# A change to a kernel

A Trainium2 kernel in raw Bass. Each change is traced through the code before it is run; then its result is given, and at the end why.

## The inputs

From the reference program:

~~~python
D_MODEL = 1024
BATCH = 1
SEQ = 256
DEPTH = 1
CTX_LEN = 256
GRID_W = 64
EPS = 1e-6
N_MOD = 6
GDN_HEADS = 8
GDN_HEAD_DIM = 128
GDN_WIDTH = GDN_HEADS * GDN_HEAD_DIM
GDN_CHUNK = 64
CONV_SIZE = 3
GLA_HEADS = 4
GLA_KEY_DIM = D_MODEL // 2
GLA_VALUE_DIM = D_MODEL
GLA_DK = GLA_KEY_DIM // GLA_HEADS
GLA_DV = GLA_VALUE_DIM // GLA_HEADS
GLA_GATE_RANK = 16
GLA_GATE_NORMALIZER = 16.0
GLA_CHUNK = 64
N_EXPERTS = 32
TOP_K = 4
D_EXPERT = D_MODEL
SWIGLU_LIMIT = 7.0
SWIGLU_ALPHA = 1.702
MOE_BLOCK = 128
IN_SPLITS = (GDN_WIDTH, GDN_WIDTH, GDN_WIDTH, GDN_WIDTH, 2 * GDN_HEADS, 2 * GDN_HEADS,
             GLA_KEY_DIM, GLA_KEY_DIM, GLA_VALUE_DIM, GLA_VALUE_DIM, 2 * GLA_GATE_RANK, 2 * D_MODEL)
D_IN = 4 * GDN_WIDTH + 4 * GDN_HEADS + 2 * GLA_KEY_DIM + 2 * GLA_VALUE_DIM + 2 * GLA_GATE_RANK + 2 * D_MODEL
F32 = jnp.float32
_first_inputs = first_inputs
_narrow_inputs = first_inputs
DEPTH_2 = 2
N_META = 16
A_HEAD_DIM = 64
A_W = D_MODEL // 2
IDX_HEADS = 8
def setup_inputs(seed=0):
    out = dict(first_inputs(seed))
    for name, value in second_inputs(seed + 1).items():
        if name != "x":
            out[name + "_2"] = value
    return out
def setup_inputs(seed=0):
    import zlib
    import numpy as np
    out = dict(_drawn_inputs(seed))
    spreads = {}
    factors = {'diff_lambda_2': 4.054}
    for name, (base, spread) in spreads.items():
        noise = np.random.default_rng([zlib.crc32(name.encode()), seed]).standard_normal(out[name].shape)
        drawn = base * np.exp(spread * noise) if base else spread * noise
        out[name] = jnp.asarray(drawn.astype(out[name].dtype))
    for name, factor in factors.items():
        out[name] = (out[name] * factor).astype(out[name].dtype)
    return out
~~~

## The kernel

This version passes the check below. Parts that the changes do not touch are left out, as marked.

~~~python
import contextlib
import math
import concourse.bass as bass
import numpy as np
from concourse import mybir
from concourse.alu_op_type import AluOpType as ALU
F32 = mybir.dt.float32
FR = mybir.dt.float32r
U32 = mybir.dt.uint32
ACT = mybir.ActivationFunctionType
AX = mybir.AxisListType
P = 128
D = 1024
KT = D // P
CTX, LAT = 256, 256
# ... lines 16 to 24 left out
E_N = 32
# ... lines 26 to 37 left out
SLOTS = 64
K_ID, K_ONE, K_BLK = 0, 128, 256
K_INC = 384
K_ROT = K_INC + 2 * P
K_STRICT = K_ROT + P
# ... lines 43 to 110 left out
    def wait(self, n=None):
# ... lines 112 to 118 left out
def stage(nc, names, held=()):
    with contextlib.ExitStack() as ctx:
        sems = [ctx.enter_context(nc.semaphore(n)) for n in names.split()]
        with nc.Block(no_gpsimd_drain=True) as block:
            yield (block, *sems)
        with nc.Block(no_gpsimd_drain=True) as block:
            every = [*sems, *held]
            @block.vector
            def _(dve):
                for s in every[0::4]:
                    dve.sem_clear(s)
            @block.scalar
            def _(act):
                for s in every[1::4]:
                    act.sem_clear(s)
            @block.tensor
            def _(pe):
                for s in every[2::4]:
                    pe.sem_clear(s)
            @block.sync
            def _(sp):
                for s in every[3::4]:
                    sp.sem_clear(s)
# ... lines 142 to 159 left out
def rsqrt_stage(nc, tag, ps, src, tiles, n, width, ones, sq, rinv, mean_of, eps=EPS):
# ... lines 161 to 179 left out
def both_types(ctx, nc, name, shape):
    with nc.sbuf_tensor(name, shape, F32) as plain:
        pass
    return plain, ctx.enter_context(nc.sbuf_tensor(f"{name}_r", shape, FR))
class Split:
    def __init__(self, raw, lo, hi, xs):
        self.raw, self.lo, self.hi, self.xs = raw, lo, hi, xs
    @classmethod
    def alloc(cls, ctx, nc, name, n):
        raw, lo = both_types(ctx, nc, f"{name}_raw", [P, KT, 8 * P])
        hi = ctx.enter_context(nc.sbuf_tensor(f"{name}_hi", [P, RING_HI, 8 * P], FR))
        xs = ctx.enter_context(nc.sbuf_tensor(f"{name}_xs", [P, RING_HI, 2, n], FR))
        return cls(raw, lo, [hi[:, i, :] for i in range(RING_HI)], xs)
def split_project(nc, tag, ps, buf, wview, blocks, tiles, rhs, n, evac):
    cols = tiles * P
    raw, lo, hi, xs = buf.raw, buf.lo, buf.hi, buf.xs
    loads = " ".join(f"{tag}_load{k}" for k in range(KT))
    with stage(nc, f"{tag}_used {tag}_mm {tag}_out {tag}_hi {tag}_lo {loads}") as (block, used, done, taken, his, los, *loaded):
        @block.sync
        def _(sp):
            with sp.Fori(0, blocks) as b:
                for k in range(KT):
                    sp.wait_ge(used, b * KT + (k + 1))
                    sp.dma_start(raw[:, k, :cols], wview(b, k)).then_inc(loaded[k], 16)
        @block.scalar
        def _(act):
            with act.Fori(0, blocks) as b:
                for k in range(KT):
                    act.wait_ge(loaded[k], b * 16 + 16)
                    act.wait_ge(used, b * KT + (k + 1 + KT - RING_HI))
                    act.activation(xs[:, k % RING_HI, 0, :n], rhs(b, k), ACT.Copy).then_inc(his, 1)
                    act.activation(hi[k % RING_HI][:, :cols], raw[:, k, :cols], ACT.Copy).then_inc(his, 1)
        @block.tensor
        def _(pe):
            pe.sem_inc(used, KT)
            with pe.Fori(0, blocks) as b:
                for k in range(KT):
                    pe.wait_ge(los, b * 2 * KT + 2 * (k + 1))
# ... lines 218 to 233 left out
        def _(dve):
            def rest(b, k):
                dve.wait_ge(his, b * 2 * KT + 2 * (k + 1))
                dve.tensor_tensor(xs[:, k % RING_HI, 1, :n], rhs(b, k), xs[:, k % RING_HI, 0, :n].bitcast(F32),
                                  ALU.subtract).then_inc(los, 1)
                dve.tensor_tensor(lo[:, k, :cols], raw[:, k, :cols], hi[k % RING_HI][:, :cols].bitcast(F32),
                                  ALU.subtract).then_inc(los, 1)
# ... lines 241 to 257 left out
RING_HI = 4
AHEAD = 2
def at(x, i):
    return x[:, bass.ds(i, 1)].squeeze(1)
def build(nc, a, out):
    with contextlib.ExitStack() as ctx:
        def sb(name, shape, c=ctx, dt=F32):
            return c.enter_context(nc.sbuf_tensor(name, shape, dt))
# ... lines 266 to 272 stand in the diff
        wba_in = ctx.enter_context(nc.semaphore("wba_in"))
        ident, ones = con[:, K_ID:K_ID + P], con[:, K_ONE:K_ONE + P]
        with contextlib.ExitStack() as mix:
            hT = sb("hT", [P, KT, TOK], mix)
            wba = sb("wba", [P, KT, 32], mix)
            prepare(nc, a, ps, con, vec, xT, modT, hT, wba, wba_in, ident, ones)
            yaT = sb("yaT", [P, GDN_H, LAT], mix)
            gdn(nc, a, ps, con, vec, hT, yaT, metaT, wba, wba_in, rows_stored, ident, ones)
# ... lines 281 to 287 stand in the diff
        def sb(name, shape):
            return ctx.enter_context(nc.sbuf_tensor(name, shape, F32))
        stg = sb("stg", [P, 8, P])
        tokens = sb("tokens", [P, NT, D])
# ... lines 292 to 318 left out
        used = [123, 22, 96, 120, P, P, P, P]
        mod_in = [ctx.enter_context(nc.semaphore(f"mod_in{s}")) for s in range(4)]
# ... lines 321 to 323 left out
        with stage(nc, "pre_rows pre_tok pre_con pre_t pre_e") as (block, rows_in, tok_in, con_in, turned, taken):
            @block.sync
            def _(sp):
                sp.dma_start(con[:, :], a["k_con"]).then_inc(con_in, 16)
# ... lines 328 to 338 left out
            def _(pe):
                pe.wait_ge(con_in, 16)
                pe.wait_ge(rows_in, 16 * (len(rows) + 2))
                for g in range(8):
                    ins = pe.transpose(ps[g // 4][:, g % 4 * P:g % 4 * P + used[g]], stg[:used[g], g, :],
                                       ident[:used[g], :used[g]])
                    if g % 4 == 3:
                        ins.then_inc(turned, 1)
                pe.wait_ge(tok_in, 32)
                for k in range(KT):
# ... lines 349 to 353 left out
                    ins.then_inc(turned, 1)
            @block.vector
            def _(dve):
                for g in range(8):
                    dve.wait_ge(turned, g // 4 + 1)
                    dve.tensor_copy(vec[:, g * P:g * P + used[g]],
                                    ps[g // 4][:, g % 4 * P:g % 4 * P + used[g]]).then_inc(taken, 1)
                for k in range(KT):
                    dve.wait_ge(turned, k + 3)
                    dve.tensor_copy(allT[:, k, :], ps[2 + k % 6][:, :]).then_inc(taken, 1)
        bmod = vec[:, V_BMOD:V_BMOD + 48]
        with stage(nc, "mod_cs mod_latent mod_mm mod_row mod_turn mod_out mix_sq mix_sum mix_var mix_std mix_inv h_gain h_scaled",
                   held=mod_in) as (block, cs_in, latent, summed, copied, turned, taken, squared, norm_sum, var, std, inv, gained, scaled):
# ... lines 367 to 373 left out
            def _(pool):
                pool.tensor_copy(xT[:, :, :], allT[:, :, CTX:TOK]).then_inc(latent, 1)
            @block.scalar
            def _(act):
                act.activation(cs[:, :, :], vec[:, V_C:V_C + 16].rearrange("p (s k) -> p k s", s=2), ACT.Silu).then_inc(cs_in, 1)
# ... lines 379 to 383 left out
            def _(pe):
                def turn(g):
# ... lines 386 to 393 left out
                    ins.then_inc(turned, 1)
# ... lines 395 to 411 left out
            def _(dve):
                def group(g):
                    if g >= 4:
                        dve.wait_ge(turned, g - 3)
                    dve.wait_ge(summed, g + 1)
                    dve.tensor_copy(rows2[:, g % 4, :], ps[g % 4][0:2, :]).then_inc(copied, 1)
                def group_out(g):
                    dve.wait_ge(turned, g + 1)
# ... lines 420 to 427 left out
                for g in range(12):
# ... lines 429 to 442 left out
                    if g == 4:
                        dve.wait_ge(taken, 4)
                        dve.tensor_scalar(gain[:, :, :], modT[:, KT:2 * KT, :], 1.0, None, ALU.add).then_inc(gained, 1)
                        dve.wait_ge(gained, 1)
                        dve.tensor_tensor(gain[:, :, :], gain[:, :, :],
                                          vec[:, V_MIX:V_MIX + KT].unsqueeze(2).broadcast_to([P, KT, 2]), ALU.mult).then_inc(gained, 1)
# ... lines 449 to 452 left out
def gdn(nc, a, ps, con, vec, hT, yaT, metaT, wba, wba_in, rows_stored, ident, ones):
    w_in = a["w_in"]
    H = GDN_H
    with contextlib.ExitStack() as ctx:
        def sb(name, shape):
            return ctx.enter_context(nc.sbuf_tensor(name, shape, F32))
        def sems(names):
            return [ctx.enter_context(nc.semaphore(f"gdn_{n}")) for n in names.split()]
        H2 = 2 * H
        gcon = sb("gcon", [P, G_N])
        hot = sb("hot2", [32, 2 * T2])
# ... lines 464 to 498 left out
        S = sb("S", [P, 2, 3, P])
# ... lines 500 to 505 left out
        loaded = [[ctx.enter_context(nc.semaphore(f"gdn_w{p}{n}")) for n in range(4)] for p in range(2)]
        def load(sp, h, n):
            col = (COL_K, COL_V, COL_Q, COL_ZA)[n] + h * P
            sp.dma_start(wq[:, h % 2, n, :, :], w_in[0, :, col:col + P]
                         .rearrange("(k p) n -> p k n", p=P)).then_inc(loaded[h % 2][n], 16)
# ... lines 511 to 625 left out
        def over(kind, d, h, ts=slice(0, NT)):
# ... lines 627 to 1027 left out
def gla(nc, a, ps, con, vec, hT, ybT, ident, ones):
# ... lines 1029 to 1032 left out
    with contextlib.ExitStack() as ctx:
        def sb(name, shape):
            return ctx.enter_context(nc.sbuf_tensor(name, shape, F32))
# ... lines 1036 to 1055 left out
        S = sb("lS", [P, 2, DV])
# ... lines 1057 to 1059 left out
        loaded = [ctx.enter_context(nc.semaphore(f"gla_w{p}")) for p in range(2)]
# ... lines 1061 to 1374 left out
def merge(nc, a, ps, hT, yaT, ybT, xT, modT):
# ... lines 1376 to 1382 left out
    with contextlib.ExitStack() as ctx:
        def sb(name, shape, dt=F32):
            return ctx.enter_context(nc.sbuf_tensor(name, shape, dt))
        raw, rest = zip(*(both_types(ctx, nc, f"mg_raw{u}", [P, W]) for u in range(RING)))
        hi = [sb(f"mg_hi{u}", [P, W], FR) for u in range(HIS)]
        xs = [sb(f"mg_xs{i}", [P, KT, 2, LAT], FR) for i in range(2)]
# ... lines 1389 to 1392 left out
        with stage(nc, "mg_his mg_los mg_used mg_xhi mg_xlo mg_done mg_taken mg_gated mg_yb " + loads) as \
                (block, his, los, used, x_hi, x_lo, done, taken, gated, yb_v, *loaded):
            def x_of(ph, k):
                return {"gate": hT[:, k, CTX:], "outa": yaT[:, k, :], "outb": ybT[:, k, :], "outm": y[:, k, :]}[ph]
            def xs_of(ph, k):
                return xs[phases.index(ph) % 2][:, k]
# ... lines 1399 to 1401 left out
            def _(sp):
                for n, (ph, h, k) in enumerate(U):
# ... lines 1404 to 1406 left out
                    sp.dma_start(raw[n % RING][:, :], w[k * P:(k + 1) * P, h * W:(h + 1) * W]).then_inc(loaded[n % RING], 16)
            @block.tensor
            def _(pe):
                for n, (ph, h, k) in enumerate(U):
                    b = done_b[ph, h]
                    pe.wait_ge(x_lo, xk[ph, k] + 1)
                    pe.wait_ge(los, n + 1)
# ... lines 1414 to 1419 left out
                    for m in range(4):
                        bank = ps[banks_of(ph, h) + m][:, 0:LAT]
# ... lines 1422 to 1433 left out
            def _(act):
                def rounded(n):
                    act.wait_ge(loaded[n % RING], n // RING * 16 + 16)
                    if n >= HIS:
                        act.wait_ge(used, n - HIS + 1)
                    act.activation(hi[n % HIS][:, :], raw[n % RING][:, :], ACT.Copy).then_inc(his, 1)
                def x_first(ph, k):
# ... lines 1441 to 1445 left out
                    act.activation(xs_of(ph, k)[:, 0, :], x_of(ph, k), ACT.Copy).then_inc(x_hi, 1)
# ... lines 1447 to 1470 left out
            def _(dve):
                def lo(n):
                    dve.wait_ge(his, n + 1)
                    dve.tensor_tensor(rest[n % RING][:, :], raw[n % RING][:, :], hi[n % HIS][:, :].bitcast(F32), ALU.subtract)\
                       .then_inc(los, 1)
                def x_second(ph, k):
                    dve.wait_ge(x_hi, xk[ph, k] + 1)
                    x = xs_of(ph, k)
                    dve.tensor_tensor(x[:, 1, :], x_of(ph, k), x[:, 0, :].bitcast(F32), ALU.subtract).then_inc(x_lo, 1)
                def sums(ph, h):
                    for m in range(4):
                        c, bank = 4 * h + m, ps[banks_of(ph, h) + m][:, 0:LAT]
                        dve.wait_ge(done, 4 * done_b[ph, h] + m + 1)
                        if ph == "outa":
                            dve.wait_ge(gated, c + 1)
                            dve.tensor_tensor(y[:, c, :], bank, ga[:, c, :], ALU.mult).then_inc(taken, 1)
                        elif ph == "outb":
                            dve.wait_ge(gated, KT + c + 1)
                            dve.tensor_tensor(yb[:, c, :], bank, ga[:, KT + c, :], ALU.mult).then_inc(yb_v, 1)
# ... lines 1490 to 1529 left out
NEXP = E_N
UNITS, HI_SLOTS, OVER_HI = 12, 6, 4
LIMIT = 7.0
ALPHA = 1.702
def stream_order():
    out = [("g", 0, q) for q in range(4)] + [("u", 0, q) for q in range(4)]
    for e in range(NEXP):
        if e + 1 < NEXP:
            out += [("g", e + 1, q) for q in range(4)]
        out += [("d", e, q) for q in range(4)]
# ... lines 1540 to 1546 stand in the diff
    place = {unit: n for n, unit in enumerate(order)}
    w_gu, w_down = a["w_gu"][0], a["w_down"][0]
    with contextlib.ExitStack() as ctx:
        def sb(name, shape, dt=F32):
            return ctx.enter_context(nc.sbuf_tensor(name, shape, dt))
        h_hi = sb("htok_hi", [P, 2, D], FR)
        h_lo = sb("htok_lo", [P, 2, D], FR)
        rankr = sb("rankr", [P, 2, RMAX, E_N])
        gate = sb("gate", [P, 2, E_N])
        flags = sb("flags", [1, NJ], mybir.dt.int32)
# ... lines 1557 to 1562 stand in the diff
                w_gu[e, q * 2 * P:(q + 1) * 2 * P, (ph == "u") * D:(ph == "u") * D + D]
# ... lines 1564 to 1583 stand in the diff
        fold = con[:, K_FOLD:K_FOLD + SLOTS]
        bgu = vec[:, 4 * P:8 * P].rearrange("p (e s m) -> p e s m", s=2, m=KT)
        def gather(pe, hot_one, bank):
            for k in range(KT):
                for x, c in ((h_hi, 0), (h_lo, SLOTS)):
                    for t in range(2):
                        ins = pe.matmul(ps[bank + k // 4][:, k % 4 * P + c:k % 4 * P + c + SLOTS], x[:, t, k * P:(k + 1) * P],
                                        hot_one[:, t, 0:SLOTS], start=(t == 0), stop=(t == 1))
# ... lines 1592 to 1597 stand in the diff
            for t in range(2):
                ins = pe.matmul(ps[bank][:, LAT:LAT + 1], hot_one[:, t, :].bitcast(F32), gates(t), start=(t == 0), stop=(t == 1))
            return ins
        def one_hot(dve, hot_one, rank):
            for t in range(2):
                ins = dve.tensor_scalar(hot_one[:, t, :], con[:, K_SLOT:K_SLOT + P], rank(t), None, ALU.is_equal)
            return ins
        def pair(e):
# ... lines 1606 to 1623 stand in the diff
                        ins = pe.matmul(ps[pair(e) + c][:, :], x[:, k, :], w[:, k * D + c * 512:k * D + c * 512 + 512],
                                        start=(q == 0 and i < 2), stop=(q == 3 and i > 5))
                        if i == 7:
# ... lines 1627 to 1647 stand in the diff
                        pe.transpose(bank[:, t * P:(t + 1) * P], hot_one, ident)
                    else:
                        ins = pe.matmul(bank[:, LAT:LAT + 1], hot_one, gate[:, t, e:e + 1], start=(t == 0), stop=(t == 1))
                        if i == 3:
                            ins.then_inc(slots, 1)
                def turn(e, h, i):
                    s, m = i // 4, i % 4
                    if i == 0:
                        pe.wait_ge(gu_out, 2 * e + 2)
                    ins = pe.matmul(ps[pair(e) + h][:, i * SLOTS:(i + 1) * SLOTS], gs[:, s, (4 * h + m) * P:(4 * h + m + 1) * P],
                                    fold, start=True, stop=True)
                    if i == 7:
                        ins.then_inc(turned, 1)
                def scatter(e, beside=None):
                    pe.wait_ge(y_out, e + 1)
                    for i in range(4):
                        t, c = i // 2, i % 2
                        ins = pe.matmul(ps[4 + i][:, :], pickTs[e % 2][:, t * P:(t + 1) * P], y[:, c * 512:(c + 1) * 512],
                                        start=False, stop=(e == NEXP - 1))
# ... lines 1667 to 1681 stand in the diff
                pe.wait_ge(gu_out, 1)
# ... lines 1683 to 1695 stand in the diff
                        unit("g", e + 1, 3)
                    else:
                        for h in range(2):
                            for i in range(8):
                                turn(e, h, i)
                    pe.wait_ge(t_free, 2 * e + 2)
                    for q in range(4):
                        if q % 2 == 0:
                            pe.wait_ge(act_ready, 2 * e + q // 2 + 1)
                        unit("d", e, q)
                    if nxt:
                        pe.wait_ge(gu_out, 2 * e + 3)
# ... lines 1708 to 1714 stand in the diff
            @block.scalar
            def _(act):
                def rounded(n):
                    act.wait_ge(loaded[n % UNITS], n // UNITS * 16 + 16)
# ... lines 1719 to 1727 stand in the diff
                                   ps.all[:, pair(e):pair(e) + 2, :], ACT.Copy).then_inc(gu_out, 1)
                def slots_out(e):
                    act.wait_ge(slots, e + 1)
                    act.activation(gslots[e % 2][:, :], ps[pair(e + 1)][:, LAT:LAT + 1], ACT.Copy, scale=1.0 / ALPHA)
                    act.activation(pickTs[e % 2][:, :], ps[pair(e + 1)][:, 0:LAT], ACT.Copy).then_inc(s_out, 1)
                def results(e):
                    act.wait_ge(used, place["d", e, 3] + 1)
                    act.wait_ge(s_out, e + 1)
                    act.activation(y.rearrange("p (b n) -> p b n", b=2), ps.all[:, pair(e):pair(e) + 2, :], ACT.Copy,
                                   scale=gslots[e % 2][:, 0:1]).then_inc(y_out, 1)
                def gated(e, h):
# ... lines 1739 to 1745 stand in the diff
                for e in range(NEXP):
                    nxt = e + 1 < NEXP
                    g0, d0, u0 = place.get(("g", e + 1, 0)), place["d", e, 0], place.get(("u", e + 1, 0))
                    if e:
                        results(e - 1)
                    if nxt:
                        rounded(g0)
                    slots_out(e)
# ... lines 1754 to 1760 stand in the diff
                    rounded(d0 + 2)
                    gated(e, 0)
                    rounded(d0 + 3)
                    gated(e, 1)
                    if nxt:
# ... lines 1766 to 1768 left out
                results(NEXP - 1)
            @block.vector
            def _(dve):
                def lo(*units):
                    for n in units:
                        dve.wait_ge(his, n + 1)
# ... lines 1775 to 1781 stand in the diff
                        dve.wait_ge(act_ready, 2 * e + h)
                    dve.tensor_tensor(g[:, :, :, :], ps[pair(e) + h][:, :].rearrange("p (s m n) -> p s m n", s=2, m=4),
                                      bgu[:, e, :, 4 * h:4 * h + 4].unsqueeze(3).broadcast_to([P, 2, 4, SLOTS]),
                                      ALU.add).then_inc(t_free, 1)
                    dve.wait_ge(t_free, 2 * e + h + 1)
                    dve.tensor_scalar(g[:, 0], g[:, 0], LIMIT, None, ALU.min).then_inc(glu, 1)
                    dve.tensor_scalar(g[:, 1], g[:, 1], LIMIT, -LIMIT, ALU.min, ALU.max).then_inc(clip, 1)
                def act_second(e, h):
                    dve.wait_ge(sig, 2 * e + h + 1)
                    dve.wait_ge(clip, 2 * e + h + 1)
                    dve.scalar_tensor_tensor(g[:, 0], g[:, 1], 1.0, sg[:, :, :], ALU.add, ALU.mult).then_inc(prod, 1)
                    dve.wait_ge(prod, 2 * e + h + 1)
                    dve.tensor_copy(acs[:, 4 * h:4 * h + 4, 0:SLOTS], g[:, 0]).then_inc(act_hi, 1)
# ... lines 1795 to 1811 stand in the diff
                    lo(d0 + 1)
                    act_second(e, 0)
                    act_first(e, 1)
                    lo(d0 + 2)
                    act_second(e, 1)
# ... lines 1817 to 1822 stand in the diff
            @block.scalar
            def _(act):
                for t in range(2):
                    act.activation(ytok[:, t, :].rearrange("p (b n) -> p b n", b=2), ps.all[:, 4 + 2 * t:6 + 2 * t, :],
                                   ACT.Copy).then_inc(in_sb, 1)
            @block.tensor
            def _(pe):
                for t in range(2):
                    pe.wait_ge(in_sb, t + 1)
                    for k in range(KT):
                        ins = pe.transpose(ps[k // 2][:, k % 2 * LAT + t * P:k % 2 * LAT + (t + 1) * P],
                                           ytok[:, t, k * P:(k + 1) * P], ident)
# ... lines 1835 to 1852 left out
        with stage(nc, over_names + " " + over_loads) as (block, hot, gath, x_out, used, his, los, gu_out, turned, t_free, glu,
# ... lines 1854 to 1857 left out
            def _(sp):
                def body(i, e, j):
                    for u in range(UNITS):
                        sp.wait_ge(used, i * UNITS + (u + 1))
# ... lines 1862 to 1870 left out
            def _(pe):
                pe.sem_inc(used, UNITS)
                def products(i, u, bank, x):
                    pe.wait_ge(los, i * UNITS + (u + 1))
                    for k in range(4):
                        first, last = u in (0, 2, 4, 6, 8, 9) and k == 0, u in (1, 3, 5, 7, 10, 11) and k == 3
                        pe.matmul(bank, x[:, k, :], hi[u % OVER_HI][:, k * 512:(k + 1) * 512], start=first, stop=False)
                        ins = pe.matmul(bank, x[:, k, :], rest[u][:, k * 512:(k + 1) * 512], start=False, stop=last)
                    ins.then_inc(used, 1)
                def turn(i, h):
                    pe.wait_ge(gu_out, i * 4 + 2 * h + 2)
                    if h:
                        pe.wait_ge(t_free, i * 2 + 1)
                    for s in range(2):
                        for m in range(4):
                            ins = pe.matmul(ps[4][:, (4 * s + m) * SLOTS:(4 * s + m + 1) * SLOTS],
                                            gs[:, h, s * 512 + m * P:s * 512 + (m + 1) * P], fold, start=True, stop=True)
                    ins.then_inc(turned, 1)
# ... lines 1889 to 1903 stand in the diff
                        if u % 2 == 0:
                            pe.wait_ge(act_ready, i * 2 + (u - 8) // 2 + 1)
                        products(i, u, ps[6 + u % 2][:, :], acs[:, (u - 8) // 2 * 4:(u - 8) // 2 * 4 + 4, :])
                    pe.wait_ge(y_out, i + 1)
                    for r in range(4):
                        for m in range(2):
                            k = 2 * r + m
                            ins = pe.matmul(ps[4 + r][:, m * LAT:(m + 1) * LAT], y[:, k * P:(k + 1) * P], pickT[:, :],
# ... lines 1912 to 1915 left out
            def _(dve):
                dve.sem_inc(added, 4)
                def act_first(v, i, e, h):
                    dve.wait_ge(turned, i * 2 + h + 1)
# ... lines 1920 to 1923 left out
                    dve.sem_inc(t_free, 1)
                    dve.tensor_scalar(g[:, 0], g[:, 0], LIMIT, None, ALU.min).then_inc(glu, 1)
                    v(dve.tensor_scalar(g[:, 1], g[:, 1], LIMIT, -LIMIT, ALU.min, ALU.max))
                def act_second(v, i, h):
# ... lines 1928 to 1931 left out
                    v(dve.tensor_tensor(g[:, 0], g[:, 0], sg[:, :, :], ALU.mult))
                    v.wait()
                    v(dve.tensor_copy(acs[:, 4 * h:4 * h + 4, 0:SLOTS], g[:, 0]))
                    v.wait()
                    v(dve.tensor_tensor(acs[:, 4 * h:4 * h + 4, SLOTS:], g[:, 0],
                                        acs[:, 4 * h:4 * h + 4, 0:SLOTS].bitcast(F32), ALU.subtract))
                    v.wait()
                    dve.sem_inc(act_ready, 1)
                def body(i, e, j):
                    v = Step(dve, act_v, i, ACT_STEPS)
                    def lo(*units):
                        for u in units:
                            dve.wait_ge(his, i * UNITS + (u + 1))
# ... lines 1945 to 1951 stand in the diff
                    lo(6, 7)
                    act_second(v, i, 0)
                    lo(8, 9)
                    act_first(v, i, e, 1)
# ... lines 1956 to 1965 left out
            def _(act):
                def body(i, e, j):
                    def rounded(*units):
                        for u in units:
                            act.wait_ge(loads[u], i * 16 + 16)
                            act.wait_ge(used, i * UNITS + (u + 1 + UNITS - OVER_HI))
                            act.activation(hi[u % OVER_HI][:, :], raw[u][:, :], ACT.Copy).then_inc(his, 1)
                    def out(c):
                        act.wait_ge(used, i * UNITS + (UNITS + 2 * c + 2))
                        act.activation(gs[:, c // 2, c % 2 * 512:c % 2 * 512 + 512], ps[c][:, :], ACT.Copy).then_inc(gu_out, 1)
                    def sigmoid(h):
# ... lines 1977 to 1983 stand in the diff
                    out(1)
                    act.wait_ge(gt_mm, i + 1)
                    act.activation(gslot[:, :], ps[6][:, LAT:LAT + 1], ACT.Copy)
                    act.activation(pickT[:, :], ps[6][:, 0:LAT], ACT.Copy).then_inc(gt_out, 1)
# ... lines 1988 to 1993 left out
                    act.wait_ge(used, i * UNITS + 2 * UNITS)
                    act.activation(y.rearrange("p (b n) -> p b n", b=2), ps.all[:, 6:8, :], ACT.Copy,
                                   scale=gslot[:, 0:1]).then_inc(y_out, 1)
# ... lines 1997 to 1999 left out
        with stage(nc, "fin1_res fin1_sq fin1_sum fin1_var fin1_std fin1_inv") as (block, res, squared, summed, var, std, inv):
# ... lines 2001 to 2015 left out
            def _(act):
                act.preload_act_table(ACT.Sqrt)
                for k in range(KT):
                    act.wait_ge(res, k + 1)
                    act.activation(sq[:, k, :], xT[:, k, :], ACT.Square).then_inc(squared, 1)
# ... lines 2021 to 2028 left out
def route(nc, a, ps, con, vec, xT, modT, ident, ones, h_hi, h_lo, rankr, gate, flags, items, first_units):
    RMAX = LAT // SLOTS
    with contextlib.ExitStack() as ctx:
        def sb(name, shape, dt=F32):
            return ctx.enter_context(nc.sbuf_tensor(name, shape, dt))
# ... lines 2034 to 2047 left out
        one = sb("one_hot", [P, TOP, 2, E_N])
# ... lines 2049 to 2053 left out
        with stage(nc, "r_w r_v r_mm r_act r_h_act r_split") as (block, w_in, on_dve, mm, on_act, h_act, h_split):
# ... lines 2055 to 2138 left out
            def _(act):
                act.wait_ge(on_dve, PR_AT)
                act.activation(pr[:, :, :], pr[:, :, :], ACT.Exp).then_inc(on_act, 1)
                for t in range(2):
                    act.wait_ge(mm, 3 + t)
                    act.activation(h_hi[:, t, :].rearrange("p (b n) -> p b n", b=2), ps.all[:, 3 + 2 * t:5 + 2 * t, :],
                                   ACT.Copy).then_inc(h_act, 1)
            @block.tensor
            def _(pe):
# ... lines 2148 to 2159 left out
                pe.matmul(ps[2][:, 0:E_N], ones, sel[:, 1, :], start=False, stop=True).then_inc(mm, 1)
# ... lines 2161 to 2204 left out
def second(nc, a, ps, con, vec, xT, metaT, rows_stored, ident, ones, out):
# ... lines 2206 to 2250 left out
    with contextlib.ExitStack() as ctx:
        def sb(name, shape, dt=F32, c=ctx):
            return c.enter_context(nc.sbuf_tensor(name, shape, dt))
# ... lines 2254 to 2264 left out
        xs_plain, xs = both_types(ctx, nc, "xs2", [P, KT, 2, T2])
# ... lines 2266 to 2333 left out
        with stage(nc, names + " " + ins_names, held=(tables_in, rows_stored)) as \
# ... lines 2335 to 2391 left out
            def _(pe):
                pend = []
                def unit(key, x, n_cols, banks, first, last, free=None):
                    n = at_u[key]
                    pe.wait_ge(los, n + 1)
                    for m in range(width_of(key) // P):
                        w_hi, w_lo = hi[n % HI2][:, m * P:(m + 1) * P], rest[n % RING2][:, m * P:(m + 1) * P]
                        bank = ps[banks + m][:, 0:n_cols]
                        if free is not None and m <= free[1] - free[0]:
                            pe.wait_ge(taken, free[0] + m + 1)
                        pe.matmul(bank, w_hi, x[:, 0, 0:n_cols], start=first, stop=False)
                        pe.matmul(bank, w_hi, x[:, 1, 0:n_cols], start=False, stop=False)
                        if pend:
                            finished(pend.pop())
                        ins = pe.matmul(bank, w_lo, x[:, 0, 0:n_cols], start=False, stop=last)
                        if last:
                            ins.then_inc(done, 1)
                    if not last:
                        ins.then_inc(used, 1)
# ... lines 2411 to 2626 left out
            def _(act):
# ... lines 2628 to 2674 left out
                def v_rows(l, i):
                    act.wait_ge(vt_mm, 8 * l + i + 1)
                    bank = ps[4 + i % 2]
# ... lines 2678 to 2710 left out
                for l in range(DEPTH2):
# ... lines 2712 to 2754 left out
                    for j, (t, half) in enumerate(outs[l]):
                        q0, n = TT2[t]
                        if half == 0:
                            act.wait_ge(ot_mm, out_n[l, t, half] + 1)
                            bank = ps[4 + j % 3][:, :].rearrange("p (c q) -> p c q", c=4)
# ... lines 2760 to 2792 left out
            def _(dve):
# ... lines 2794 to 2969 left out
                def turned_rest(l, i):
# ... lines 2971 to 2973 left out
                    dve.wait_ge(turned, grp[l, i] + 1)
# ... lines 2975 to 3012 left out
                def gated(l):
                    dve.wait_ge(silu, l + 1)
                    dve.wait_ge(lam_v, 2)
                    for j, (t, half) in enumerate(outs[l]):
                        if half:
                            q0, n = TT2[t]
                            dve.wait_ge(ot_mm, out_n[l, t, half] + 1)
                            bank = ps[4 + j % 3][:, 0:2 * P].rearrange("p (c q) -> p c q", c=2)
# ... lines 3021 to 3070 left out
                dve.tensor_copy(hT[:, :, META:], xT[:, :, :]).then_inc(h_in, 1)
# ... lines 3072 to 3162 left out
def kernel(**inputs):
    import concourse.bacc as bacc
    from concourse.bass_utils import run_bass_kernel_spmd
    nc, arrays, aps = setup(bacc, inputs)
    out = nc.dram_tensor("out", (1, LAT, D), F32, kind="ExternalOutput").ap()
    build(nc, aps, out)
    r = run_bass_kernel_spmd(nc, [arrays], core_ids=[0])
    return r.results[0]["out"]
def setup(bacc, inputs):
    nc = bacc.Bacc("TRN2", target_bir_lowering=False, num_devices=1)
    arrays, aps = {}, {}
    given = dict(inputs)
    given["k_con"] = constants()
    given["k_gdn"] = constants_gdn()
    given["k_cs"], given["k_dec"], given["k_hot"], given["k_causal"] = constants2()
    for name, x in given.items():
# ... lines 3179 to 3183 stand in the diff
~~~

## The check

Each version is built for the chip and then run in the instruction-level simulator with its race detector on. The run must end, and the outputs must be finite and agree with the reference within bounds. A version can fail by a data race, a semaphore race, a deadlock, NaN or inf, wrong values, a read of memory that it has not written, or a refusal by the build. The simulator fills memory that was never written with NaN and refuses most reads of bytes that still belong to an earlier tile. The race detector takes semaphore waits and drains, with what follows from them, as order. Queue order serves between TensorE's matmuls and transposes, except in the row-tile case below; on another engine it does not order a compute instruction's write after an earlier compute instruction's read, whatever the distance. It also counts as data races, when nothing orders them, two engines on one PSUM bank and 32-partition quadrant, reads included; two matmuls from different row tiles of one tiling mode into one bank and quadrant; and two Pool instructions in which different Q7 cores both read or both write the same 16 partitions, the cores being counted from each operand's start partition. A wait on an engine's compute instruction covers its earlier compute instructions. Most reads of SBUF or PSUM bytes last written under another tensor's name are refused, padding included.

## Change 1, to the kernel above

~~~diff
--- before.py
+++ after.py
@@ -266,7 +266,7 @@
         ps = Banks(ctx.enter_context(nc.psum_tensor("banks", [P, 8, 512], F32)))
         con = sb("con", [P, K_N])
         vec = sb("vec", [P, 8 * P])
-        xT = sb("xT", [P, KT, LAT])
+        xT, xT_r = both_types(ctx, nc, "xT", [P, KT, LAT])
         modT = sb("modT", [P, 48, 2])
         metaT = sb("metaT", [P, KT, META])
         rows_stored = ctx.enter_context(nc.semaphore("bias_rows_stored"))
@@ -281,7 +281,7 @@
             ybT = sb("ybT", [P, KT, LAT], mix)
             gla(nc, a, ps, con, vec, hT, ybT, ident, ones)
             merge(nc, a, ps, hT, yaT, ybT, xT, modT)
-        experts(nc, a, ps, con, vec, xT, modT, ident, ones)
+        experts(nc, a, ps, con, vec, xT, xT_r, modT, ident, ones)
         second(nc, a, ps, con, vec, xT, metaT, rows_stored, ident, ones, out)
 def prepare(nc, a, ps, con, vec, xT, modT, hT, wba, wba_in, ident, ones):
     with contextlib.ExitStack() as ctx:
@@ -1540,7 +1540,7 @@
         if e + 1 < NEXP:
             out += [("u", e + 1, q) for q in range(4)]
     return out
-def experts(nc, a, ps, con, vec, xT, modT, ident, ones):
+def experts(nc, a, ps, con, vec, xT, xT_r, modT, ident, ones):
     RMAX = LAT // SLOTS
     NJ = RMAX * E_N
     order = stream_order()
@@ -1557,6 +1557,8 @@
         items = sb("items", [1, NJ], mybir.dt.int32)
         raw, rest = zip(*(both_types(ctx, nc, f"moe_raw{u}", [P, 16 * P]) for u in range(UNITS)))
         loaded = [ctx.enter_context(nc.semaphore(f"unit_in{u}")) for u in range(UNITS)]
+        x_kept = ctx.enter_context(nc.semaphore("x_kept"))
+        kept = a["x_kept"].rearrange("p (k t) -> p k t", k=KT)
         def load_unit(sp, n):
             ph, e, q = order[n]
             w = w_down[e, q * 2 * P:(q + 1) * 2 * P, :] if ph == "d" else \
@@ -1564,20 +1566,22 @@
             sp.dma_start(raw[n % UNITS][:, :].rearrange("p (k n) -> p k n", k=2),
                          w.rearrange("(k p) n -> p k n", p=P)).then_inc(loaded[n % UNITS], 16)
         def first_units(sp):
+            sp.dma_start(kept, xT[:, :, :]).then_inc(x_kept, 16)
             for n in range(UNITS):
                 load_unit(sp, n)
         route(nc, a, ps, con, vec, xT, modT, ident, ones, h_hi, h_lo, rankr, gate, flags, items, first_units)
         hi = [sb(f"moe_hi{s}", [P, 16 * P], FR) for s in range(HI_SLOTS - 1)]
         sum_f, last_hi = both_types(ctx, nc, "moe_yT", [P, 16 * P])
         hi.append(last_hi)
-        pick = sb("pick", [P, 2, 2, 2 * SLOTS], FR)
-        pickTs = [sb(f"pickT{i}", [2 * SLOTS, LAT]) for i in range(2)]
+        pick = sb("pick", [P, 2, 2, 2, 2 * SLOTS], FR)
+        pickTs = [sb("pickT0", [2 * SLOTS, LAT])[:, :], con[:, K_STRICT:K_STRICT + LAT]]
         gslots = [sb(f"gate_slot{i}", [2 * SLOTS, 1]) for i in range(2)]
         pickT, gslot = pickTs[0], gslots[0]
-        xs = sb("moe_xs", [P, 2, KT, 2 * SLOTS], FR)
+        xs_own = sb("moe_xs", [P, 2, KT, 2 * SLOTS], FR)
+        xs_lent = xT_r[:, :, :].rearrange("p k t -> p (k t)").rearrange("p (j k n) -> p j k n", j=2, k=KT)
         gs = sb("gu_tok", [P, 2, D])
         g = sb("gu", [P, 2, 4, SLOTS])
-        sg = sb("sg", [P, 4, SLOTS])
+        sg = con[:, K_INC:K_INC + 4 * SLOTS].rearrange("p (m n) -> p m n", m=4)
         y_sb, acs = both_types(ctx, nc, "y_tok", [P, KT, 2 * SLOTS])
         y = y_sb[:, :, :].rearrange("p k n -> p (k n)")
         gcur = sb("gate_cur", [P, 2])
@@ -1592,6 +1596,10 @@
             return ins
         def gathered(bank):
             return ps.all[:, bank:bank + 2, :].rearrange("p b (k n) -> p (b k) n", k=4)
+        def xs_of(e):
+            return (xs_lent if e // 2 % 2 == 0 else xs_own)[:, e % 2]
+        def hot_at(e):
+            return pick[:, e // 2 % 2, :, e % 2, :]
         def slots_of(pe, hot_one, gates, bank):
             for t in range(2):
                 pe.transpose(ps[bank][:, t * P:(t + 1) * P], hot_one[:, t, :].bitcast(F32), ident)
@@ -1606,18 +1614,20 @@
             return 2 * (e % 2)
         names = ("hot gath x_out his los used gu_out turned t_free glu clip sig prod act_hi act_ready slots s_out y_out "
                  "scat")
-        with stage(nc, names, held=loaded) as (block, hot, gath, x_out, his, los, used, gu_out, turned, t_free, glu, clip,
+        with stage(nc, names, held=[*loaded, x_kept]) as (block, hot, gath, x_out, his, los, used, gu_out, turned, t_free, glu, clip,
                                                sig, prod, act_hi, act_ready, slots, s_out, y_out, scat):
             @block.sync
             def _(sp):
                 for n in range(UNITS, len(order)):
                     sp.wait_ge(used, n - UNITS + 1)
+                    if n - UNITS == place["u", NEXP - 3, 3]:
+                        sp.dma_start(xT[:, :, :], kept).then_inc(x_kept, 16)
                     load_unit(sp, n)
             @block.tensor
             def _(pe):
                 def unit(ph, e, q, beside=None):
                     n = place[ph, e, q]
-                    x = (acs if ph == "d" else xs[:, e % 2])[:, 2 * q:2 * q + 2, :]
+                    x = (acs if ph == "d" else xs_of(e))[:, 2 * q:2 * q + 2, :]
                     pe.wait_ge(los, n + 1)
                     for i in range(8):
                         k, w, c = i // 4, (hi[n % HI_SLOTS], rest[n % UNITS])[i // 2 % 2], i % 2
@@ -1627,21 +1637,23 @@
                             ins.then_inc(used, 1)
                         if beside is not None:
                             beside(i)
-                def fetch(e, i):
-                    k, t = (4 + i // 4) % KT, i % 2
-                    x, c = ((h_hi, 0), (h_lo, SLOTS))[i // 2 % 2]
+                def fetch_part(r, bank, i):
+                    k, t, x = (4 + i // 2) % KT, i % 2, (h_hi, h_lo)[r % 2]
+                    return pe.matmul(ps[bank + k // 4][:, k % 4 * P:(k % 4 + 1) * P], x[:, t, k * P:(k + 1) * P],
+                                     pick[:, r // 2 % 2, t, :, 0:SLOTS], start=(t == 0), stop=(t == 1))
+                def fetch(n, i):
+                    r = n + 1
                     if i == 0:
-                        pe.wait_ge(hot, e + 1)
-                        if e >= 2:
-                            pe.wait_ge(y_out, e - 1)
-                    if i == 16 and e:
-                        pe.wait_ge(s_out, e)
-                    ins = pe.matmul(ps[pair(e) + k // 4][:, k % 4 * P + c:k % 4 * P + c + SLOTS], x[:, t, k * P:(k + 1) * P],
-                                    pick[:, e % 2, t, 0:SLOTS], start=(t == 0), stop=(t == 1))
-                    if i == 31:
+                        pe.wait_ge(hot, r // 2 * 2 + 2)
+                        if n >= 2:
+                            pe.wait_ge(y_out, n - 1)
+                    if i == 8:
+                        pe.wait_ge(s_out, n)
+                    ins = fetch_part(r, pair(n), i)
+                    if i == 15:
                         ins.then_inc(gath, 1)
                 def slots_in(e, i):
-                    bank, t, hot_one = ps[pair(e + 1)], i % 2, pick[:, e % 2, i % 2, :].bitcast(F32)
+                    bank, t, hot_one = ps[pair(e + 1)], i % 2, hot_at(e)[:, i % 2, :].bitcast(F32)
                     if i == 0 and e:
                         pe.wait_ge(y_out, e)
                     if i < 2:
@@ -1667,15 +1679,17 @@
                         if i == 3:
                             ins.then_inc(scat, 1)
                         if beside is not None:
-                            for j in range(5):
-                                beside(5 * i + j)
+                            beside(i)
                 def slots_then_fetch(e, i):
                     if i < 4:
                         slots_in(e, i)
-                    elif e + 1 < NEXP:
+                    elif e + 2 < NEXP:
                         fetch(e + 1, i - 4)
-                for i in range(32):
-                    fetch(0, i)
+                pe.wait_ge(hot, 2)
+                for r in range(2):
+                    for i in range(16):
+                        ins = fetch_part(r, 2 * r, i)
+                ins.then_inc(gath, 1)
                 pe.wait_ge(x_out, 1)
                 for q in range(4):
                     unit("g", 0, q)
@@ -1683,13 +1697,13 @@
                 unit("u", 0, 0)
                 unit("u", 0, 1, lambda i: slots_then_fetch(0, i))
                 unit("u", 0, 2)
-                for i in range(4, 32):
+                for i in range(4, 16):
                     fetch(1, i)
                 unit("u", 0, 3)
                 for e in range(NEXP):
-                    nxt, far = e + 1 < NEXP, e + 2 < NEXP
+                    nxt, far = e + 1 < NEXP, e + 3 < NEXP
                     if nxt:
-                        pe.wait_ge(x_out, e + 2)
+                        pe.wait_ge(x_out, min(e + 2, NEXP - 1))
                         unit("g", e + 1, 0)
                         unit("g", e + 1, 1, lambda i: turn(e, 0, i))
                         unit("g", e + 1, 2, lambda i: turn(e, 1, i))
@@ -1708,7 +1722,7 @@
                         unit("u", e + 1, 0)
                         unit("u", e + 1, 1, lambda i: slots_then_fetch(e + 1, i))
                         scatter(e, (lambda i: fetch(e + 2, 4 + i)) if far else None)
-                        unit("u", e + 1, 2, (lambda i: fetch(e + 2, 24 + i)) if far else None)
+                        unit("u", e + 1, 2, (lambda i: fetch(e + 2, 8 + i)) if far else None)
                         unit("u", e + 1, 3)
                     else:
                         scatter(e)
@@ -1719,9 +1733,13 @@
                     if n >= HI_SLOTS:
                         act.wait_ge(used, n - HI_SLOTS + 1)
                     act.activation(hi[n % HI_SLOTS][:, :], raw[n % UNITS][:, :], ACT.Copy).then_inc(his, 1)
-                def x_of(e):
-                    act.wait_ge(gath, e + 1)
-                    act.activation(xs[:, e % 2], gathered(pair(e)), ACT.Copy).then_inc(x_out, 1)
+                def x_of(n, *rounds):
+                    act.wait_ge(gath, n + 1)
+                    for r, bank in rounds or [(n + 1, pair(n))]:
+                        xs, c = (xs_lent, xs_own)[r // 2 % 2], r % 2 * SLOTS
+                        ins = act.activation(xs[:, :, :, c:c + SLOTS].rearrange("p j k n -> p k j n"),
+                                             gathered(bank).rearrange("p k (j n) -> p k j n", j=2), ACT.Copy)
+                    ins.then_inc(x_out, 1)
                 def out(ph, e):
                     act.wait_ge(used, place[ph, e, 3] + 1)
                     act.activation(gs[:, (ph == "u") * 1, :].rearrange("p (b n) -> p b n", b=2),
@@ -1739,7 +1757,8 @@
                     act.wait_ge(glu, 2 * e + h + 1)
                     act.activation(sg[:, :, :], g[:, 0], ACT.Silu, scale=ALPHA).then_inc(sig, 1)
                 act.preload_act_table(ACT.Silu)
-                x_of(0)
+                act.wait_ge(x_kept, 16)
+                x_of(0, (0, 0), (1, 2))
                 for n in range(8):
                     rounded(n)
                 out("g", 0)
@@ -1754,7 +1773,8 @@
                     if nxt:
                         for q in range(1, 4):
                             rounded(g0 + q)
-                        x_of(e + 1)
+                        if e + 2 < NEXP:
+                            x_of(e + 1)
                     rounded(d0)
                     out("u", e)
                     rounded(d0 + 1)
@@ -1775,7 +1795,7 @@
                         dve.tensor_tensor(rest[n % UNITS][:, :], raw[n % UNITS][:, :], hi[n % HI_SLOTS][:, :].bitcast(F32),
                                           ALU.subtract).then_inc(los, 1)
                 def hot_of(e):
-                    one_hot(dve, pick[:, e % 2], lambda t: rankr[:, t, 0, e:e + 1]).then_inc(hot, 1)
+                    one_hot(dve, hot_at(e), lambda t: rankr[:, t, 0, e:e + 1]).then_inc(hot, 1)
                 def act_first(e, h):
                     dve.wait_ge(turned, 2 * e + h + 1)
                     if e or h:
@@ -1795,17 +1815,18 @@
                     dve.wait_ge(act_hi, 2 * e + h + 1)
                     dve.tensor_tensor(acs[:, 4 * h:4 * h + 4, SLOTS:], g[:, 0],
                                       acs[:, 4 * h:4 * h + 4, 0:SLOTS].bitcast(F32), ALU.subtract).then_inc(act_ready, 1)
-                hot_of(0)
-                hot_of(1)
+                for e in range(4):
+                    hot_of(e)
                 lo(*range(8))
                 for e in range(NEXP):
                     nxt = e + 1 < NEXP
                     g0, d0, u0 = place.get(("g", e + 1, 0)), place["d", e, 0], place.get(("u", e + 1, 0))
                     if nxt:
                         lo(g0)
-                        if e + 2 < NEXP:
+                        if e % 2 and e + 4 < NEXP:
                             dve.wait_ge(slots, e + 1)
-                            hot_of(e + 2)
+                            hot_of(e + 3)
+                            hot_of(e + 4)
                         lo(g0 + 1, g0 + 2, g0 + 3)
                     lo(d0)
                     act_first(e, 0)
@@ -1817,6 +1838,7 @@
                     lo(d0 + 3)
                     if nxt:
                         lo(u0, u0 + 1, u0 + 2, u0 + 3)
+                dve.wait_ge(x_kept, 32)
         yT = sum_f[:, :].rearrange("p (k t) -> p k t", k=KT)
         ytok = raw[0][:, :].rearrange("p (t n) -> p t n", t=2)
         with stage(nc, "yt_sb yt_mm yt_v") as (block, in_sb, mm, on_dve):
@@ -1889,15 +1911,15 @@
                 def body(i, e, j):
                     pe.wait_ge(hot, i + 1)
                     pe.wait_ge(added, i * 4 + 4)
-                    gather(pe, pick[:, 0], 0).then_inc(gath, 1)
+                    gather(pe, hot_at(0), 0).then_inc(gath, 1)
                     pe.wait_ge(x_out, i + 1)
                     for u in range(8):
-                        products(i, u, ps[u // 2][:, :], xs[:, 0, u % 2 * 4:u % 2 * 4 + 4, :])
+                        products(i, u, ps[u // 2][:, :], xs_own[:, 0, u % 2 * 4:u % 2 * 4 + 4, :])
                         if u == 3:
                             turn(i, 0)
                         if u == 5:
                             pe.wait_ge(gcol, i + 1)
-                            slots_of(pe, pick[:, 0], lambda t: gcur[:, t:t + 1], 6).then_inc(gt_mm, 1)
+                            slots_of(pe, hot_at(0), lambda t: gcur[:, t:t + 1], 6).then_inc(gt_mm, 1)
                     turn(i, 1)
                     pe.wait_ge(gt_out, i + 1)
                     for u in range(8, 12):
@@ -1945,7 +1967,7 @@
                             dve.tensor_tensor(rest[u][:, :], raw[u][:, :], hi[u % OVER_HI][:, :].bitcast(F32),
                                               ALU.subtract).then_inc(los, 1)
                     dve.tensor_copy(gcur[:, :], gate[:, :, bass.ds(e, 1)].squeeze(2)).then_inc(gcol, 1)
-                    one_hot(dve, pick[:, 0],
+                    one_hot(dve, hot_at(0),
                             lambda t: rankr[:, t, :, :].rearrange("p r e -> p (r e)")[:, bass.ds(j, 1)]).then_inc(hot, 1)
                     lo(0, 1, 2, 3, 4, 5)
                     act_first(v, i, e, 0)
@@ -1977,7 +1999,7 @@
                         act.wait_ge(glu, i * 2 + h + 1)
                         act.activation(sg[:, :, :], g[:, 0], ACT.Sigmoid, scale=ALPHA).then_inc(sig, 1)
                     act.wait_ge(gath, i + 1)
-                    act.activation(xs[:, 0], gathered(0), ACT.Copy).then_inc(x_out, 1)
+                    act.activation(xs_own[:, 0], gathered(0), ACT.Copy).then_inc(x_out, 1)
                     rounded(0, 1, 2, 3, 4, 5)
                     out(0)
                     rounded(6, 7)
@@ -3179,5 +3201,6 @@
         x = np.ascontiguousarray(x)
         arrays["in_" + name] = x
         aps[name] = nc.dram_tensor("in_" + name, x.shape, mybir.dt.from_np(x.dtype), kind="ExternalInput").ap()
+    aps["x_kept"] = nc.dram_tensor("x_kept", (P, KT * LAT), F32, kind="Internal").ap()
     aps["bias_rows"] = nc.dram_tensor("bias_rows", (P, 12, 2 * T2), F32, kind="Internal").ap()
     return nc, arrays, aps
~~~

### Trace

1. The diff's hunks, in order.
 - build: `xT` becomes a `both_types` pair, F32 `xT` and FR `xT_r`, with `xT_r` passed to `experts`.
 - experts setup: semaphore `x_kept`, DRAM view `kept`. `first_units` first saves `xT`.
 - Buffers: `pick` becomes [P,2,2,2,128]; `pickTs[1]` is `con` columns 768..1023; `sg` is `con` columns 384..639; `xs_own` plus `xs_lent` over `xT_r`.
 - Helpers `xs_of`, `hot_at`; `held` gains `x_kept`.
 - sync: a restore of `xT` at unit u(29,3).
 - PE: `fetch` becomes a 16-matmul round for a pair of experts, `r = n + 1`; prologue of rounds 0 and 1; `far` and the `x_out` wait change.
 - ACT: `x_of(n)` scatters a round into both experts' xs; `x_of` is dropped for n=31.
 - DVE: one-hots are made two at a time; final `wait_ge(x_kept, 32)`.
 - over stage: `hot_at(0)`, `xs_own`.
 - setup: the DRAM tensor `x_kept`.

2. Lending `xT`. Is it saved before ACT overwrites it? The sync DMA increments `x_kept` by 16 and ACT does `act.wait_ge(x_kept, 16)` before `x_of(0)`. The Trainium skill says that only the full 16 means all data has landed, and this wait asks for 16. Route's reads end with its stage.

3. Restoring `xT`. Unit u(e+1,3) sits at 8+12e+11, so u(29,3) is 355; n = 367 < 384, hence the branch is reached after `used` ≥ 356. `xs_of(29)`: 29//2 = 14, even, lent. Experts 30 and 31 use `xs_own`. The last lent reader is therefore u(29,3), exactly the awaited unit. DVE waits for 32 before the stage ends, and the restored bytes carry the name `xT`.

4. Layout of a round. Matmul output is 128 columns, j*64+slot, from `pick[:, r//2 % 2, t, :, 0:SLOTS]`. ACT puts it at `xs[:, j, k, c:c+64]`, c = 0 for h_hi and 64 for h_lo. That is the old hi/lo layout per expert. Source and destination shapes are both [128,8,2,64].

5. Counts of `x_out`. `x_of(0)` gives 1 (rounds 0,1); `x_of(n)` gives n+1 with round n+1, up to n=30, so 31. Expert 2 (e=1) waits for 3, which is round 3; a middle one, expert 16 (e=15), waits for 17, which is round 17; expert 31 (e=30) waits for min(32,31)=31, which is round 31. The data are present each time.

6. Overwriting xs. Round 4 (n=3) goes to lent, read by experts 0 and 1. `fetch(3)` is issued in PE iteration 1, after u(1,3) of iteration 0, and ACT waits for its `gath`. Matmuls finish in program order, so that wait covers the old reads. Round 6 (n=5) comes in iteration 3, after u(3,3) of iteration 2: the same closure.

7. One-hots. The start makes 4. At odd e, `slots` ≥ e+1 precedes `hot_of(e+3)` and `hot_of(e+4)`: e=1 overwrites experts 0,1 with 4,5 after slots_in(1); e=27 makes 30,31, total 32. `fetch(30)` has r=31 and waits for 32. `slots_in(31)` follows that fetch on PE. The count agrees, with no cycle: slots_in(e) is issued in PE iteration e-1.

8. PSUM for ordinary fetches. `fetch(n)` i=0..7 has k=4..7, bank pair(n)+1; i=8..15 has k=0..3, bank pair(n). slots_in(n-1) uses `ps[pair(n)]`, and `if i == 8: pe.wait_ge(s_out, n)` holds until slots_out(n-1) has read it. `y_out` ≥ n-1 covers results(n-2). The prologue uses banks 0..3, and PE waits for `x_out` 1 before g(0,0).

9. What went with the dropped fetch(31)? Formerly it waited for `s_out` 31 at i=16 and led to `x_out` 32, which g(31,0) awaited. Now `far` at e=29 is 32<32, false, and `e + 2 < NEXP` in slots_then_fetch(30) is false. Neither fetch(31) nor x_of(31) exists. Does anything else hold g(31,0) behind slots_out(30)?

10. The accesses: slots_in(30) writes `ps[pair(31)]` = bank 2. slots_out(30) on ACT reads `ps[pair(e + 1)][:, LAT:LAT + 1]` and `[:, 0:LAT]`, bank 2, after `slots` ≥ 31. Unit g(31,0) writes `ps[pair(e) + c][:, :]`, banks 2 and 3, whole, with start=True.

11. PE's waits from slots_in(30) (in u(30,1), iteration 29) to g(31,0):
 - scatter(29): `y_out` ≥ 30, which is results(29), the first item of ACT iteration 30.
 - u(30,2) and u(30,3): `los` only.
 - iteration 30: `x_out` ≥ 31, which is x_of(30), done in ACT iteration 29.
 - g(31,0): `los` ≥ its place+1, hence `his` from `rounded(g0)`.

12. ACT iteration 30 runs `results(29)`, `rounded(g0)`, `slots_out(30)`, then `rounded(g0 + q)`. Everything PE awaits, `his` of g0 included, is issued before slots_out(30). DVE's lo(g0) also waits for that `his` alone. `s_out` 31 is awaited on PE by no one before g(31,0); scatter(30)'s `y_out` 31 comes much later. So ACT's reads of bank 2 and PE's writes of bank 2 are unordered. The PE loop and `unit` are fully printed, so no unseen wait hides there.

13. Does the earlier e escape? For e=29, g(30,0) waits for `x_out` 31, from gath of fetch(30), which waited for `s_out` 30, slots_out(29). Closed. Only expert 31 is open. The skill says two engines on one bank and quadrant must be kept apart by a semaphore, since the hardware does not arbitrate.

14. Lent `con` columns. 384..639 lies between K_INC and K_ROT. 768..1023 goes 128 columns past K_STRICT if that block is P wide; where K_SLOT and K_FOLD sit is in lines left out, so this is not judged. The over stage uses `hot_at(0)` and `xs_own[:, 0]` consistently.

15. Forecast: steps 9 to 12 give a certain missing order near the end of the expert stream: ACT slots_out(30) reads PSUM bank 2 while PE may begin g(31,0) in it. Nothing earlier in the printed lines fails. A data race on a PSUM bank is expected; the unseen `con` layout is the lesser risk.

Verdict before the run: it fails with a data race (chance of passing: 6 in 100).

### Result

The version failed with a data race.

~~~text
PsumBankConflict: PSUM bank conflict (core 0): PE WRITE(banks) and the earlier Activation READ(banks) both use PSUM bank 2, partitions 0-31, and nothing orders them: the earlier instruction is Activation instruction #1287 and engine PE is only synchronized with Activation instructions through #1285.
Prior Instruction I-17240 : ACT Activation out=[dt.float32@pickT0_set:[[256, 128], [1, 256]]] in=[dt.float32@banks_set+1024:[[4096, 128], [1, 256]], 0, 1, 0] func=ActivationFunctionType.Copy  update:S[s_out]++1
Current Instruction I-15447 :  PE Matmult wait:S[los]>=369 out=[dt.float32@banks_set+1024:[[4096, 128], [1, 512]]] in=[dt.float32r@moe_hi2_set:[[2048, 128], [1, 512]], dt.float32r@moe_xs_set+1024:[[2048, 128], [1, 128]]] start_tensor_calc=True stop_tensor_calc=False tile_size=(128, 128) tile_position=(0, 0) 
~~~

## Trying a fix

Steps 9 to 12 found it: `los>=369` marks g(31,0), place 368, writing bank 2; Activation #1287 is `slots_out(30)` copying into `pickTs[0]`, and PE is synchronized only through #1285. PE needs `s_out` 31, formerly awaited in fetch(31), before that unit.

~~~diff
--- before.py
+++ after.py
@@ -1705,4 +1705,5 @@
                     if nxt:
                         pe.wait_ge(x_out, min(e + 2, NEXP - 1))
+                        pe.wait_ge(s_out, e + 1)
                         unit("g", e + 1, 0)
                         unit("g", e + 1, 1, lambda i: turn(e, 0, i))
~~~

The wait puts both reads of `slots_out(30)` before g(31,0). For earlier e, `fetch(e + 1)` has already waited for this count. No cycle arises: ACT needs `results(29)`, `rounded(368)` with `used` 363, and `slots` 31, all from PE work issued before the wait. The main remaining risk is the lent `con` columns 896 to 1023, whose owner stands in left-out lines, and anything in later stages that the race hid. Chance of passing: 85 in 100.

The patched version passed the check.

The run confirms that `pe.wait_ge(s_out, e + 1)` closes the race and that no second fault lay behind it in the simulator; the patched version was not run on a chip. It cures the fault. Up to e=29 the wait repeats one already made in `fetch(e + 1)`; at e=30 it adds the missing order. No part of the change is given up, only the overlap of `slots_out(30)` with g(31,0).

## Why change 1 failed

The rule that decides the case is in the check and in the Trainium skill's page on PSUM: two engines on one bank and quadrant need a semaphore between them. Before the change, `fetch(31)` waited for `s_out` 31 at `i == 16`, and g(31,0) waited for the `x_out` 32 that followed. The page reports a hardware error and wrong data for such a collision, so a run on a chip could go wrong too (not tried).

The trace in hindsight. Steps 9 to 12 decided it and hold. Recounted: u(29,3) is 355, its restore falls at n=367 of 384, `hot` totals 4 + 28 = 32, and `x_out` ends at 31. Step 14 left the `con` columns beyond K_STRICT unjudged, since they rest on left-out lines. The patched version keeps that lending, the `xT` lending and the paired rounds, and it passed, so the check found no fault in them.

To carry over. When a change drops the last trip of a pipelined fetch, list the waits inside that fetch and check, for each, what else orders the accesses that it kept apart, such as the next write to a PSUM bank after its last reader on another engine.
